# A change to a kernel

A Trainium2 kernel in Tile. Each change is traced through the code before it is run; then its result is given, and at the end why.

## The inputs

From the reference program:

~~~python
D_MODEL = 2048
BATCH = 1
SEQ = 512
DEPTH = 1
CHUNK = 64
D_MIX = D_MODEL
SB_WIDTH = D_MIX // 2
LRU_WIDTH = D_MIX - SB_WIDTH
SB_HEAD_DIM = 128
SB_HEADS = SB_WIDTH // SB_HEAD_DIM
LRU_BLOCKS = 8
LRU_BLOCK_DIM = LRU_WIDTH // LRU_BLOCKS
CONV_WIDTH = 4
LRU_C = 8.0
Q_BLOCK = 128
EPS = 1e-6
D_IN = 4 * SB_WIDTH + 2 * LRU_WIDTH
kernel_name = "hybrid_stickbreaking_rglru_block"
_drawn_inputs = setup_inputs
def setup_inputs(seed: int = 0) -> dict:
    key = jax.random.key(seed)
    ks = jax.random.split(key, 14)
    L = DEPTH
    x = jax.random.normal(ks[0], (BATCH, SEQ, D_MODEL), jnp.float32)
    norm_gain = 1.0 + 0.02 * jax.random.normal(ks[1], (L, D_MODEL), jnp.float32)
    w_in = jax.random.normal(ks[2], (L, D_MODEL, D_IN), jnp.float32) * D_MODEL ** -0.5
    q_norm_gain = 1.0 + 0.02 * jax.random.normal(ks[3], (L, SB_HEAD_DIM), jnp.float32)
    k_norm_gain = 1.0 + 0.02 * jax.random.normal(ks[4], (L, SB_HEAD_DIM), jnp.float32)
    conv_w = jax.random.normal(ks[5], (L, CONV_WIDTH, LRU_WIDTH), jnp.float32) * CONV_WIDTH ** -0.5
    conv_b = 0.01 * jax.random.normal(ks[6], (L, LRU_WIDTH), jnp.float32)
    lru_w_a = jax.random.normal(ks[7], (L, LRU_BLOCKS, LRU_BLOCK_DIM, LRU_BLOCK_DIM), jnp.float32) * LRU_BLOCK_DIM ** -0.5
    lru_b_a = 0.01 * jax.random.normal(ks[8], (L, LRU_WIDTH), jnp.float32)
    lru_w_x = jax.random.normal(ks[9], (L, LRU_BLOCKS, LRU_BLOCK_DIM, LRU_BLOCK_DIM), jnp.float32) * LRU_BLOCK_DIM ** -0.5
    lru_b_x = 0.01 * jax.random.normal(ks[10], (L, LRU_WIDTH), jnp.float32)
    u = jax.random.uniform(ks[11], (L, LRU_WIDTH), jnp.float32, minval=0.9, maxval=0.999)
    s = u ** (1.0 / LRU_C)
    lru_lambda = jnp.log(s) - jnp.log1p(-s)
    w_out = jax.random.normal(ks[12], (L, D_MIX, D_MODEL), jnp.float32) * D_MIX ** -0.5
    return {"x": x, "norm_gain": norm_gain, "w_in": w_in, "q_norm_gain": q_norm_gain,
            "k_norm_gain": k_norm_gain, "conv_w": conv_w, "conv_b": conv_b,
            "lru_w_a": lru_w_a, "lru_b_a": lru_b_a, "lru_w_x": lru_w_x, "lru_b_x": lru_b_x,
            "lru_lambda": lru_lambda, "w_out": w_out}
def setup_inputs(seed=0):
    import zlib
    import numpy as np
    out = dict(_drawn_inputs(seed))
    spreads = {}
    factors = {'norm_gain': 5.178,
     'q_norm_gain': 8.0,
     'k_norm_gain': 8.0,
     'conv_b': 8.869,
     'lru_b_a': 64.0,
     'lru_b_x': 64.0}
    for name, (base, spread) in spreads.items():
        noise = np.random.default_rng([zlib.crc32(name.encode()), seed]).standard_normal(out[name].shape)
        drawn = base * np.exp(spread * noise) if base else spread * noise
        out[name] = __import__('jax').numpy.asarray(drawn.astype(out[name].dtype))
    for name, factor in factors.items():
        out[name] = (out[name] * factor).astype(out[name].dtype)
    return out
~~~

## The kernel

This version passes the check below.

~~~python
from contextlib import ExitStack
import concourse.bass as bass
import concourse.tile as tile
from concourse import mybir
from concourse.masks import make_identity
from concourse._compat import with_exitstack
F32 = mybir.dt.float32
F32R = mybir.dt.float32r
BF16 = mybir.dt.bfloat16
U32 = mybir.dt.uint32
AF = mybir.ActivationFunctionType
ALU = mybir.AluOpType
AX = mybir.AxisListType
EPS = 1e-6
NEG = -1.0e30
@with_exitstack
def hybrid_block_kernel(ctx: ExitStack, tc: tile.TileContext, x, norm_gain, w_in, q_norm_gain,
                        k_norm_gain, conv_w, conv_b, lru_w_a, lru_b_a, lru_w_x, lru_b_x,
                        lru_lambda, w_out, out):
    nc = tc.nc
    P = 128
    S = 512
    D = 2048
    KT = D // P
    TT = S // P
    KC = 2
    x2 = x[0]
    out2 = out[0]
    w_in_v = w_in[0].rearrange("(kt p) (a s c) -> p kt a s c", p=P, a=3, s=2)
    w_out_v = w_out[0].rearrange("(kt p) n -> p kt n", p=P)
    x_v = x2.rearrange("(tt p) d -> p tt d", p=P)
    const = ctx.enter_context(tc.tile_pool(name="const", bufs=1))
    xy_pool = ctx.enter_context(tc.tile_pool(name="xy", bufs=33))
    raw_pool = ctx.enter_context(tc.tile_pool(name="raw", bufs=4))
    wsp = ctx.enter_context(tc.tile_pool(name="wsp", bufs=4))
    qk_pool = ctx.enter_context(tc.tile_pool(name="qk", bufs=2))
    v_pool = ctx.enter_context(tc.tile_pool(name="v", bufs=2))
    y_pool = ctx.enter_context(tc.tile_pool(name="y", bufs=13))
    sp_pool = ctx.enter_context(tc.tile_pool(name="sp", bufs=1))
    wk = ctx.enter_context(tc.tile_pool(name="wk", bufs=12))
    small = ctx.enter_context(tc.tile_pool(name="small", bufs=2))
    ps_mm = ctx.enter_context(tc.tile_pool(name="ps_mm", bufs=4, space=bass.MemoryType.PSUM))
    ps_z = ctx.enter_context(tc.tile_pool(name="ps_z", bufs=2, space=bass.MemoryType.PSUM))
    ps_a = ctx.enter_context(tc.tile_pool(name="ps_a", bufs=2, space=bass.MemoryType.PSUM))
    def wtile(name):
        return wk.tile([P, 516], F32, tag="wk", name=name)
    nc.scalar.preload_act_table_set("natural_log_exp_and_others")
    ident = const.tile([P, P], F32, name="ident")
    make_identity(nc, ident)
    gain = const.tile([P, KT], F32, name="gain")
    nc.gpsimd.dma_start(gain, norm_gain[0].rearrange("(kt p) -> p kt", p=P))
    qg = const.tile([P, 1], F32, name="qg")
    nc.gpsimd.dma_start(qg, q_norm_gain[0].rearrange("(p o) -> p o", o=1))
    kg = const.tile([P, 1], F32, name="kg")
    nc.gpsimd.dma_start(kg, k_norm_gain[0].rearrange("(p o) -> p o", o=1))
    cw = const.tile([P, 4, 8], F32, name="cw")
    nc.gpsimd.dma_start(cw, conv_w[0].rearrange("w (g p) -> p w g", p=P))
    pv = const.tile([P, 4, 8], F32, name="pv")
    for i, src in enumerate((conv_b, lru_b_a, lru_b_x, lru_lambda)):
        nc.gpsimd.dma_start(pv[:, i, :], src[0].rearrange("(g p) -> p g", p=P))
    epsb = const.tile([P, 1], F32, name="epsb")
    nc.gpsimd.memset(epsb, EPS)
    identb = const.tile([P, P], BF16, name="identb")
    nc.gpsimd.tensor_copy(identb, ident)
    tmpm = const.tile([P, P], F32, name="tmpm")
    nc.gpsimd.memset(tmpm, 0.0)
    nc.gpsimd.affine_select(out=tmpm, in_=tmpm, pattern=[[1, P]], compare_op=ALU.is_gt, fill=NEG,
                            base=0, channel_multiplier=-1)
    maskneg = const.tile([P, P], BF16, name="maskneg")
    nc.gpsimd.tensor_copy(maskneg, tmpm)
    tmpt = const.tile([P, P], F32, name="tmpt")
    nc.gpsimd.memset(tmpt, -1.0)
    nc.gpsimd.affine_select(out=tmpt, in_=tmpt, pattern=[[-1, P]], compare_op=ALU.is_ge, fill=0.0,
                            base=0, channel_multiplier=1)
    negtri = const.tile([P, P], F32R, name="negtri")
    nc.vector.tensor_copy(negtri, tmpt)
    ones = const.tile([P, P], F32, name="ones")
    nc.gpsimd.memset(ones, 1.0)
    onesr = const.tile([P, P], F32R, name="onesr")
    nc.vector.tensor_copy(onesr, ones)
    negones = const.tile([P, P], F32R, name="negones")
    nc.vector.tensor_scalar(out=negones, in0=ones, scalar1=-1.0, scalar2=None, op0=ALU.mult)
    nc.vector.tensor_scalar(out=kg, in0=kg, scalar1=float(P) ** -0.5, scalar2=None, op0=ALU.mult)
    cneg = const.tile([P, 8], F32, name="cneg")
    cpos = const.tile([P, 8], F32, name="cpos")
    lam = pv[:, 3, :]
    la = const.tile([P, 8], F32, name="la")
    lb = const.tile([P, 8], F32, name="lb")
    lc = const.tile([P, 8], F32, name="lc")
    nc.scalar.activation(la, lam, AF.Abs)
    nc.scalar.activation(la, la, AF.Exp, scale=-1.0)
    nc.vector.tensor_scalar(out=lb, in0=la, scalar1=2.0, scalar2=None, op0=ALU.add)
    nc.vector.reciprocal(out=lb, in_=lb)
    nc.vector.tensor_tensor(out=la, in0=la, in1=lb, op=ALU.mult)
    nc.vector.tensor_tensor(out=lb, in0=la, in1=la, op=ALU.mult)
    nc.vector.tensor_scalar(out=lc, in0=lb, scalar1=1.0 / 15, scalar2=1.0 / 13, op0=ALU.mult, op1=ALU.add)
    for k in (11, 9, 7, 5, 3, 1):
        nc.vector.tensor_tensor(out=lc, in0=lc, in1=lb, op=ALU.mult)
        nc.vector.tensor_scalar(out=lc, in0=lc, scalar1=1.0 / k, scalar2=None, op0=ALU.add)
    nc.vector.tensor_tensor(out=lc, in0=lc, in1=la, op=ALU.mult)
    nc.vector.tensor_scalar(out=lb, in0=lam, scalar1=-1.0, scalar2=0.0, op0=ALU.mult, op1=ALU.max)
    nc.vector.scalar_tensor_tensor(out=lc, in0=lc, scalar=2.0, in1=lb, op0=ALU.mult, op1=ALU.add)
    nc.vector.tensor_scalar(out=cneg, in0=lc, scalar1=-8.0, scalar2=None, op0=ALU.mult)
    nc.vector.tensor_scalar(out=cpos, in0=lc, scalar1=8.0, scalar2=None, op0=ALU.mult)
    xh, xl = [], []
    ss = const.tile([P, TT, 8], F32, name="ss")
    def load_x(c):
        t = raw_pool.tile([P, TT, 256], F32, tag="raw", name=f"x{c}")
        step = 128 if c == 0 else 256
        for o in range(0, 256, step):
            nc.sync.dma_start(t[:, :, o:o + step], x_v[:, :, c * 256 + o:c * 256 + o + step])
        return t
    def prep_x(c, xt):
        for j in range(2):
            kt = 2 * c + j
            ps = ps_a.tile([P, 512], F32, tag="a", name=f"xp{kt}")
            for tt in range(TT):
                nc.tensor.transpose(ps[:, tt * P:(tt + 1) * P],
                                    xt[:, tt, j * P:(j + 1) * P], ident)
            h = xy_pool.tile([P, S], F32R, tag="xy", name=f"xh{kt}")
            l = xy_pool.tile([P, S], F32R, tag="xy", name=f"xl{kt}")
            nc.scalar.activation(h, ps, AF.Copy, scale=gain[:, kt:kt + 1])
            nc.vector.scalar_tensor_tensor(out=l, in0=ps, scalar=gain[:, kt:kt + 1], in1=h.bitcast(F32),
                                           op0=ALU.mult, op1=ALU.subtract)
            xh.append(h)
            xl.append(l)
    def square_x(c, xt):
        for tt in range(TT):
            junk = wtile(f"sq{c}_{tt}")
            nc.scalar.activation(junk[:, 0:256], xt[:, tt, :], AF.Square,
                                 accum_out=ss[:, tt, c:c + 1])
    rtok = const.tile([P, TT], F32, name="rtok")
    rbc = const.tile([P, S], F32, name="rbc")
    def prep_rstd():
        nc.vector.tensor_reduce(out=rtok, in_=ss, axis=AX.X, op=ALU.add)
        nc.scalar.activation(rtok, rtok, AF.Ln, scale=1.0 / D, bias=epsb)
        nc.scalar.activation(rtok, rtok, AF.Exp, scale=-0.5)
        ps = ps_a.tile([P, 512], F32, tag="a", name="rps")
        for tt in range(TT):
            dg = small.tile([P, P], F32, tag="dg", name=f"dg{tt}")
            nc.vector.tensor_scalar(out=dg, in0=ident, scalar1=rtok[:, tt:tt + 1], scalar2=None, op0=ALU.mult)
            nc.tensor.matmul(ps[:, tt * P:(tt + 1) * P], lhsT=ones, rhs=dg, start=True, stop=True)
        nc.scalar.copy(rbc, ps)
    def load_w(src, name):
        t = raw_pool.tile([P, KC, 512], F32, tag="raw", name=name)
        if len(src.shape) == 4:
            for s in range(2):
                nc.sync.dma_start(t[:, :, 256 * s:256 * s + 256], src[:, :, s, :])
        else:
            nc.sync.dma_start(t, src)
        return t
    def split_w(raw, j, name):
        h = wsp.tile([P, 512], F32R, tag="wh", name=f"h{name}")
        l = wsp.tile([P, 512], F32R, tag="wl", name=f"l{name}")
        nc.scalar.copy(h, raw[:, j, :])
        nc.vector.tensor_tensor(out=l, in0=raw[:, j, :], in1=h.bitcast(F32), op=ALU.subtract)
        return h, l
    def in_group(a, p, vfirst, name, first=False):
        banks = [ps_mm.tile([P, 512], F32, tag="mm", name=f"{name}b{i}") for i in range(4)]
        NC = KT // KC
        def load(c):
            return load_w(w_in_v[:, KC * c:KC * c + KC, a, :, 256 * p:256 * p + 256], f"{name}r{c}")
        if first:
            xts, raws = [load_x(0)], [load(0)]
            prep_x(0, xts[0])
            xts.append(load_x(1))
            raws.append(load(1))
        for c in range(NC):
            raw = raws[c] if first else load(c)
            hl = [split_w(raw, j, f"{name}_{c}_{j}") for j in range(KC)]
            if first:
                square_x(c, xts[c])
                if c + 1 < NC:
                    prep_x(c + 1, xts[c + 1])
                else:
                    prep_rstd()
                if c + 2 < NC:
                    xts.append(load_x(c + 2))
                    raws.append(load(c + 2))
            for b in range(4):
                for j in range(KC):
                    kt = KC * c + j
                    st, sp = kt == 0, kt == KT - 1
                    wh, wl = hl[j]
                    if vfirst and b < 2:
                        for u in range(2):
                            tt = 2 * b + u
                            o = banks[b][:, u * 256:(u + 1) * 256]
                            ts = slice(tt * P, (tt + 1) * P)
                            s0 = st and u == 0
                            nc.tensor.matmul(o, lhsT=xh[kt][:, ts], rhs=wh[:, 0:256], start=s0, stop=False,
                                             skip_group_check=True)
                            nc.tensor.matmul(o, lhsT=xh[kt][:, ts], rhs=wl[:, 0:256], start=False, stop=False,
                                             skip_group_check=True)
                            nc.tensor.matmul(o, lhsT=xl[kt][:, ts], rhs=wh[:, 0:256], start=False, stop=sp,
                                             skip_group_check=True)
                    else:
                        cs = slice(b * P, (b + 1) * P)
                        nc.tensor.matmul(banks[b], lhsT=wh[:, cs], rhs=xh[kt], start=st, stop=False)
                        nc.tensor.matmul(banks[b], lhsT=wh[:, cs], rhs=xl[kt], start=False, stop=False)
                        nc.tensor.matmul(banks[b], lhsT=wl[:, cs], rhs=xh[kt], start=False, stop=sp)
        return banks
    qks = {}
    def qk_epilogue(bank, which, h):
        n = f"{which}{h}"
        qr = bank
        sq = wtile(f"s{n}")[:, 0:512]
        nc.scalar.activation(sq, qr, AF.Square)
        sqh = sp_pool.tile([P, S], F32R, tag="sqh", name=f"sh{n}")
        sql = sp_pool.tile([P, S], F32R, tag="sql", name=f"sl{n}")
        nc.scalar.copy(sqh, sq)
        nc.vector.tensor_tensor(out=sql, in0=sq, in1=sqh.bitcast(F32), op=ALU.subtract)
        ps = ps_a.tile([P, 512], F32, tag="a", name=f"ss{n}")
        nc.tensor.matmul(ps, lhsT=onesr, rhs=sqh, start=True, stop=False)
        nc.tensor.matmul(ps, lhsT=onesr, rhs=sql, start=False, stop=True)
        nc.scalar.activation(sq, ps, AF.Ln, scale=1.0 / P, bias=epsb)
        nc.scalar.activation(sq, sq, AF.Exp, scale=-0.5)
        g = qg if which == "q" else kg
        nc.vector.scalar_tensor_tensor(out=qr, in0=sq, scalar=g, in1=qr, op0=ALU.mult, op1=ALU.mult)
        hi = qk_pool.tile([P, S], F32R, tag=f"{which}h", name=f"{n}h")
        lo = qk_pool.tile([P, S], F32R, tag=f"{which}l", name=f"{n}l")
        nc.scalar.copy(hi, qr)
        nc.vector.tensor_tensor(out=lo, in0=qr, in1=hi.bitcast(F32), op=ALU.subtract)
        qks[n] = (hi, lo)
    def silu_sig(src, name):
        e = wtile(f"e{name}")[:, 0:512]
        nc.scalar.activation(e, src, AF.Abs)
        nc.scalar.activation(e, e, AF.Exp, scale=-1.0)
        nc.scalar.activation(e, e, AF.Ln, bias=1.0)
        nc.vector.scalar_tensor_tensor(out=e, in0=src, scalar=0.0, in1=e, op0=ALU.min, op1=ALU.subtract)
        nc.scalar.activation(e, e, AF.Exp)
        return e
    def evac(bank, name):
        g = wtile(f"v{name}")[:, 0:512]
        nc.vector.tensor_tensor(out=g, in0=bank, in1=rbc, op=ALU.mult)
        return g
    def silu_gate(g, name):
        e = silu_sig(g, name)
        nc.gpsimd.tensor_tensor(out=g, in0=g, in1=e, op=ALU.mult)
        return g
    ys = [None] * KT
    woff = [0, 512, 896, 1152]
    def attention_weights(h):
        qh, ql = qks[f"q{h}"]
        kh, kl = qks[f"k{h}"]
        wt = sp_pool.tile([P, 1280], F32, tag="w", name=f"w{h}", bufs=2)
        sps = {}
        for kb in (3, 2, 1, 0):
            q0 = 128 * kb
            n = S - q0
            off = 128 if kb == 3 else 0
            nz = n + off
            z = ps_z.tile([P, 512], F32, tag="z", name=f"z{h}_{kb}")
            ks = slice(q0, q0 + P)
            qs = slice(q0 - off, S)
            nc.tensor.matmul(z[:, 0:nz], lhsT=kh[:, ks], rhs=qh[:, qs], start=True, stop=False, skip_group_check=True)
            nc.tensor.matmul(z[:, 0:nz], lhsT=kh[:, ks], rhs=ql[:, qs], start=False, stop=False, skip_group_check=True)
            nc.tensor.matmul(z[:, 0:nz], lhsT=kl[:, ks], rhs=qh[:, qs], start=False, stop=False, skip_group_check=True)
            nc.tensor.matmul(z[:, off:off + P], lhsT=identb, rhs=maskneg, start=False, stop=True,
                             skip_group_check=True)
            zz = z[:, off:nz]
            e = wtile(f"sp{h}_{kb}")[:, 0:n]
            nc.scalar.activation(e, zz, AF.Abs)
            nc.scalar.activation(e, e, AF.Exp, scale=-1.0)
            nc.scalar.activation(e, e, AF.Ln, bias=1.0)
            nc.vector.scalar_tensor_tensor(out=e, in0=zz, scalar=0.0, in1=e, op0=ALU.max, op1=ALU.add)
            sh = sp_pool.tile([P, nz], F32R, tag=f"sh{kb}", name=f"sh{h}_{kb}")
            sl = sp_pool.tile([P, nz], F32R, tag=f"sl{kb}", name=f"sl{h}_{kb}")
            if off:
                nc.gpsimd.memset(sh[:, 0:off].bitcast(F32), 0.0)
                nc.gpsimd.memset(sl[:, 0:off].bitcast(F32), 0.0)
            nc.scalar.copy(sh[:, off:nz], e)
            nc.vector.tensor_tensor(out=sl[:, off:nz], in0=e, in1=sh[:, off:nz].bitcast(F32), op=ALU.subtract)
            sps[kb] = (sh, sl)
            for kb2 in (3, 2, 1, 0):
                if kb2 < kb:
                    continue
                sh2, sl2 = sps[kb2]
                lw = negtri if kb2 == kb else negones
                w2 = sh2.shape[-1]
                o = z[:, nz - w2:nz]
                nc.tensor.matmul(o, lhsT=lw, rhs=sh2, start=False, stop=False, skip_group_check=True)
                nc.tensor.matmul(o, lhsT=lw, rhs=sl2, start=False, stop=(kb2 == kb), skip_group_check=True)
            nc.scalar.activation(wt[:, woff[kb]:woff[kb] + n], zz, AF.Exp)
        return wt
    def attention_values(h, wt, v, gate):
        hp = h % 2
        o = ps_a.tile([P, 512], F32, tag="a", name=f"o{h}")
        for kb in range(4):
            nc.tensor.matmul(o[:, 128 * kb:512], lhsT=v[:, kb, hp * P:(hp + 1) * P],
                             rhs=wt[:, woff[kb]:woff[kb] + S - 128 * kb], start=(kb == 0), stop=(kb == 3),
                             skip_group_check=True)
        y = y_pool.tile([P, S], F32, tag="y", name=f"y{h}")
        nc.vector.tensor_tensor(out=y, in0=o, in1=gate, op=ALU.mult)
        ys[h] = y
    def lru(g, xbank, gbank):
        n = f"l{g}"
        wg = small.tile([P, 2, P], F32, tag="wg", name=f"wg{g}")
        nc.sync.dma_start(wg[:, 0, :], lru_w_a[0, g])
        nc.sync.dma_start(wg[:, 1, :], lru_w_x[0, g])
        xpad = xbank
        xc = wtile(f"xc{n}")[:, 0:512]
        nc.vector.tensor_scalar(out=xc, in0=xpad[:, 0:512], scalar1=cw[:, 0, g:g + 1], scalar2=pv[:, 0, g:g + 1],
                                op0=ALU.mult, op1=ALU.add)
        for i in range(1, 4):
            nc.vector.scalar_tensor_tensor(out=xc, in0=xpad[:, i:i + 512], scalar=cw[:, i, g:g + 1], in1=xc,
                                           op0=ALU.mult, op1=ALU.add)
        gates = []
        for i in range(2):
            ps = ps_a.tile([P, 512], F32, tag="a", name=f"gt{i}{n}")
            nc.tensor.matmul(ps, lhsT=wg[:, i, :], rhs=xc, start=True, stop=True)
            b = pv[:, 1 + i, g:g + 1]
            p = wtile(f"gp{i}{n}")[:, 0:512]
            nc.scalar.activation(p, ps, AF.Identity, bias=b)
            gates.append(silu_sig(p, f"{i}{n}"))
        r, ig = gates
        nc.gpsimd.tensor_tensor(out=ig, in0=ig, in1=xc, op=ALU.mult)
        c_pos, c_neg = cpos[:, g:g + 1], cneg[:, g:g + 1]
        t = wtile(f"t{n}")[:, 0:512]
        q = wtile(f"q{n}")[:, 0:512]
        p = wtile(f"p{n}")[:, 0:512]
        nc.vector.tensor_scalar(out=t, in0=r, scalar1=c_pos, scalar2=None, op0=ALU.mult)
        nc.scalar.activation(q, r, AF.Square, scale=c_pos)
        nc.scalar.activation(r, r, AF.Exp, scale=c_neg)
        nc.vector.scalar_tensor_tensor(out=p, in0=q, scalar=42.0, in1=q, op0=ALU.add, op1=ALU.mult)
        nc.vector.scalar_tensor_tensor(out=p, in0=p, scalar=840.0, in1=q, op0=ALU.add, op1=ALU.mult)
        nc.vector.scalar_tensor_tensor(out=p, in0=p, scalar=5040.0, in1=t, op0=ALU.add, op1=ALU.mult)
        nc.vector.scalar_tensor_tensor(out=p, in0=p, scalar=2.0 / 5040.0, in1=r, op0=ALU.mult, op1=ALU.mult)
        nc.scalar.activation(q, r, AF.Square)
        nc.vector.tensor_scalar(out=q, in0=q, scalar1=-1.0, scalar2=1.0, op0=ALU.mult, op1=ALU.add)
        nc.vector.tensor_scalar(out=t, in0=t, scalar1=0.5, scalar2=None, op0=ALU.is_lt)
        nc.vector.copy_predicated(out=q, mask=t.bitcast(U32), data=p)
        nc.vector.tensor_scalar(out=q, in0=q, scalar1=2.0 ** -62, scalar2=None, op0=ALU.max)
        nc.scalar.activation(q, q, AF.Ln)
        nc.scalar.activation(q, q, AF.Exp, scale=0.5)
        nc.vector.tensor_tensor(out=ig, in0=ig, in1=q, op=ALU.mult)
        y = y_pool.tile([P, S], F32, tag="y", name=f"y{n}")
        nc.vector.tensor_tensor_scan(out=y, data0=r, data1=ig, initial=0.0, op0=ALU.mult, op1=ALU.add)
        gate = silu_gate(gbank, n)
        nc.vector.tensor_tensor(out=y, in0=y, in1=gate, op=ALU.mult)
        ys[8 + g] = y
    def finish_vg(p, banks, wts):
        v = v_pool.tile([P, TT, 256], F32, tag="v", name=f"v{p}")
        for tt in range(TT):
            nc.scalar.activation(v[:, tt, :], banks[tt // 2][:, (tt % 2) * 256:(tt % 2) * 256 + 256], AF.Copy,
                                 scale=rtok[:, tt:tt + 1])
        gs = [evac(banks[2 + i], f"s{2 * p + i}") for i in range(2)]
        gates = [silu_gate(gs[i], f"s{2 * p + i}") for i in range(2)]
        for i in range(2):
            attention_values(2 * p + i, wts[i], v, gates[i])
    yh, yl = {}, {}
    def split_y(ks):
        for k in ks:
            h = xy_pool.tile([P, S], F32R, tag="xy", name=f"yh{k}")
            l = xy_pool.tile([P, S], F32R, tag="xy", name=f"yl{k}")
            nc.scalar.copy(h, ys[k])
            nc.vector.tensor_tensor(out=l, in0=ys[k], in1=h.bitcast(F32), op=ALU.subtract)
            yh[k], yl[k] = h, l
    for p in range(4):
        banks = in_group(0, p, False, f"qk{p}", p == 0)
        banks = [evac(banks[i], f"qk{p}_{i}") for i in range(4)]
        for i in range(2):
            qk_epilogue(banks[i], "q", 2 * p + i)
        for i in range(2):
            qk_epilogue(banks[2 + i], "k", 2 * p + i)
        wts = [attention_weights(2 * p + i) for i in range(2)]
        banks = in_group(2, p, False, f"xg{p}")
        xg = []
        for i in range(2):
            xpad = wtile(f"xpad{p}_{i}")
            nc.gpsimd.memset(xpad[:, 0:3], 0.0)
            nc.vector.tensor_tensor(out=xpad[:, 3:515], in0=banks[i], in1=rbc, op=ALU.mult)
            xg.append(xpad)
        xg += [evac(banks[2 + i], f"gl{p}_{i}") for i in range(2)]
        for i in range(2):
            lru(2 * p + i, xg[i], xg[2 + i])
        banks = in_group(1, p, True, f"vg{p}")
        finish_vg(p, banks, wts)
    split_y(range(16))
    for n in range(4):
        banks = [ps_mm.tile([P, 512], F32, tag="mm", name=f"ob{n}_{i}") for i in range(4)]
        ns = slice(n * 512, (n + 1) * 512)
        for c in range(KT // KC):
            raw = load_w(w_out_v[:, KC * c:KC * c + KC, ns], f"or{n}_{c}")
            hl = [split_w(raw, j, f"o{n}_{c}_{j}") for j in range(KC)]
            for tt in range(TT):
                ts = slice(tt * P, (tt + 1) * P)
                for j in range(KC):
                    kt = KC * c + j
                    st, sp = kt == 0, kt == KT - 1
                    wh, wl = hl[j]
                    nc.tensor.matmul(banks[tt], lhsT=yh[kt][:, ts], rhs=wh, start=st, stop=False)
                    nc.tensor.matmul(banks[tt], lhsT=yh[kt][:, ts], rhs=wl, start=False, stop=False)
                    nc.tensor.matmul(banks[tt], lhsT=yl[kt][:, ts], rhs=wh, start=False, stop=sp)
        for tt in range(TT):
            xr = wtile(f"xr{n}_{tt}")[:, 0:512]
            nc.scalar.dma_start(xr, x2[tt * P:(tt + 1) * P, ns])
            nc.vector.tensor_tensor(out=xr, in0=banks[tt], in1=xr, op=ALU.add)
            nc.sync.dma_start(out2[tt * P:(tt + 1) * P, ns], xr)
_INS = ["x", "norm_gain", "w_in", "q_norm_gain", "k_norm_gain", "conv_w", "conv_b", "lru_w_a", "lru_b_a",
        "lru_w_x", "lru_b_x", "lru_lambda", "w_out"]
_OUTS = [((1, 512, 2048), "float32")]
def kernel(**inputs):
    import numpy as _np
    import concourse.bacc as _bacc
    import concourse.tile as _tile
    from concourse import mybir as _mybir
    from concourse.bass_utils import run_bass_kernel_spmd as _run
    nc = _bacc.Bacc("TRN2", target_bir_lowering=False, num_devices=1)
    arrays, args = {}, []
    for name in _INS:
        a = _np.ascontiguousarray(inputs[name])
        arrays[f"in_{name}_dram"] = a
        args.append(nc.dram_tensor(f"in_{name}_dram", a.shape, _mybir.dt.from_np(a.dtype), kind="ExternalInput").ap())
    for i, (shape, dtype) in enumerate(_OUTS):
        dt = _mybir.dt.from_np(_np.dtype(dtype))
        args.append(nc.dram_tensor(f"out_{i}_dram", shape, dt, kind="ExternalOutput").ap())
    with _tile.TileContext(nc, schedule_with_timeline_sim=True) as tc:
        hybrid_block_kernel(tc, *args)
    r = _run(nc, [arrays], core_ids=[0])
    got = tuple(r.results[0][f"out_{i}_dram"] for i in range(len(_OUTS)))
    return got[0]
~~~

## The check

Each version is built for the chip and then run in the instruction-level simulator with its race detector on. The run must end, and the outputs must be finite and agree with the reference within bounds. A version can fail by a data race, a semaphore race, a deadlock, NaN or inf, wrong values, a read of memory that it has not written, or a refusal by the build. The simulator fills memory that was never written with NaN and refuses most reads of bytes that still belong to an earlier tile. Tile gives a tile its slot at its first write; tiles of one tag take their slots in the order in which the code first writes them, while other ready work may be reordered; a deadlock over slots is found when the kernel is built.

## Change 1, to the kernel above

~~~diff
--- before.py
+++ after.py
@@ -24,6 +24,7 @@
     KT = D // P
     TT = S // P
     KC = 2
+    order = [0, 1, 8, 9, 2, 3, 10, 11, 4, 5, 12, 13, 14, 15, 6, 7]
     x2 = x[0]
     out2 = out[0]
     w_in_v = w_in[0].rearrange("(kt p) (a s c) -> p kt a s c", p=P, a=3, s=2)
@@ -34,16 +35,18 @@
     raw_pool = ctx.enter_context(tc.tile_pool(name="raw", bufs=4))
     wsp = ctx.enter_context(tc.tile_pool(name="wsp", bufs=4))
     qk_pool = ctx.enter_context(tc.tile_pool(name="qk", bufs=2))
-    v_pool = ctx.enter_context(tc.tile_pool(name="v", bufs=2))
-    y_pool = ctx.enter_context(tc.tile_pool(name="y", bufs=13))
+    v_pool = ctx.enter_context(tc.tile_pool(name="v", bufs=1))
+    y_pool = ctx.enter_context(tc.tile_pool(name="y", bufs=4))
     sp_pool = ctx.enter_context(tc.tile_pool(name="sp", bufs=1))
-    wk = ctx.enter_context(tc.tile_pool(name="wk", bufs=12))
+    wk = ctx.enter_context(tc.tile_pool(name="wk", bufs=2))
+    dram = ctx.enter_context(tc.tile_pool(name="dram", bufs=1, space=bass.MemoryType.DRAM))
     small = ctx.enter_context(tc.tile_pool(name="small", bufs=2))
     ps_mm = ctx.enter_context(tc.tile_pool(name="ps_mm", bufs=4, space=bass.MemoryType.PSUM))
     ps_z = ctx.enter_context(tc.tile_pool(name="ps_z", bufs=2, space=bass.MemoryType.PSUM))
     ps_a = ctx.enter_context(tc.tile_pool(name="ps_a", bufs=2, space=bass.MemoryType.PSUM))
-    def wtile(name):
-        return wk.tile([P, 516], F32, tag="wk", name=name)
+    TAGS = {"ev": 8, "ae": 3, "lw": 8, "qn": 2, "se": 2}
+    def wtile(name, tag="ev"):
+        return wk.tile([P, 516], F32, tag=tag, name=name, bufs=TAGS[tag])
     nc.scalar.preload_act_table_set("natural_log_exp_and_others")
     ident = const.tile([P, P], F32, name="ident")
     make_identity(nc, ident)
@@ -62,13 +65,13 @@
     nc.gpsimd.memset(epsb, EPS)
     identb = const.tile([P, P], BF16, name="identb")
     nc.gpsimd.tensor_copy(identb, ident)
-    tmpm = const.tile([P, P], F32, name="tmpm")
+    tmpm = wtile("tmpm", "lw")[:, 0:P]
     nc.gpsimd.memset(tmpm, 0.0)
     nc.gpsimd.affine_select(out=tmpm, in_=tmpm, pattern=[[1, P]], compare_op=ALU.is_gt, fill=NEG,
                             base=0, channel_multiplier=-1)
     maskneg = const.tile([P, P], BF16, name="maskneg")
     nc.gpsimd.tensor_copy(maskneg, tmpm)
-    tmpt = const.tile([P, P], F32, name="tmpt")
+    tmpt = wtile("tmpt", "lw")[:, 0:P]
     nc.gpsimd.memset(tmpt, -1.0)
     nc.gpsimd.affine_select(out=tmpt, in_=tmpt, pattern=[[-1, P]], compare_op=ALU.is_ge, fill=0.0,
                             base=0, channel_multiplier=1)
@@ -126,7 +129,7 @@
             xl.append(l)
     def square_x(c, xt):
         for tt in range(TT):
-            junk = wtile(f"sq{c}_{tt}")
+            junk = wtile(f"sq{c}_{tt}", "lw")
             nc.scalar.activation(junk[:, 0:256], xt[:, tt, :], AF.Square,
                                  accum_out=ss[:, tt, c:c + 1])
     rtok = const.tile([P, TT], F32, name="rtok")
@@ -204,7 +207,7 @@
     def qk_epilogue(bank, which, h):
         n = f"{which}{h}"
         qr = bank
-        sq = wtile(f"s{n}")[:, 0:512]
+        sq = wtile(f"s{n}", "qn")[:, 0:512]
         nc.scalar.activation(sq, qr, AF.Square)
         sqh = sp_pool.tile([P, S], F32R, tag="sqh", name=f"sh{n}")
         sql = sp_pool.tile([P, S], F32R, tag="sql", name=f"sl{n}")
@@ -222,8 +225,8 @@
         nc.scalar.copy(hi, qr)
         nc.vector.tensor_tensor(out=lo, in0=qr, in1=hi.bitcast(F32), op=ALU.subtract)
         qks[n] = (hi, lo)
-    def silu_sig(src, name):
-        e = wtile(f"e{name}")[:, 0:512]
+    def silu_sig(src, name, tag):
+        e = wtile(f"e{name}", tag)[:, 0:512]
         nc.scalar.activation(e, src, AF.Abs)
         nc.scalar.activation(e, e, AF.Exp, scale=-1.0)
         nc.scalar.activation(e, e, AF.Ln, bias=1.0)
@@ -235,10 +238,17 @@
         nc.vector.tensor_tensor(out=g, in0=bank, in1=rbc, op=ALU.mult)
         return g
     def silu_gate(g, name):
-        e = silu_sig(g, name)
+        e = silu_sig(g, name, "se")
         nc.gpsimd.tensor_tensor(out=g, in0=g, in1=e, op=ALU.mult)
         return g
     ys = [None] * KT
+    y_dram = dram.tile([KT, P, S], F32, name="y_dram")
+    SPILL = 12
+    def finish_y(k, y):
+        if order.index(k) < SPILL:
+            nc.sync.dma_start(y_dram[k], y)
+        else:
+            ys[k] = y
     woff = [0, 512, 896, 1152]
     def attention_weights(h):
         qh, ql = qks[f"q{h}"]
@@ -259,7 +269,7 @@
             nc.tensor.matmul(z[:, off:off + P], lhsT=identb, rhs=maskneg, start=False, stop=True,
                              skip_group_check=True)
             zz = z[:, off:nz]
-            e = wtile(f"sp{h}_{kb}")[:, 0:n]
+            e = wtile(f"sp{h}_{kb}", "ae")[:, 0:n]
             nc.scalar.activation(e, zz, AF.Abs)
             nc.scalar.activation(e, e, AF.Exp, scale=-1.0)
             nc.scalar.activation(e, e, AF.Ln, bias=1.0)
@@ -292,14 +302,14 @@
                              skip_group_check=True)
         y = y_pool.tile([P, S], F32, tag="y", name=f"y{h}")
         nc.vector.tensor_tensor(out=y, in0=o, in1=gate, op=ALU.mult)
-        ys[h] = y
+        finish_y(h, y)
     def lru(g, xbank, gbank):
         n = f"l{g}"
         wg = small.tile([P, 2, P], F32, tag="wg", name=f"wg{g}")
         nc.sync.dma_start(wg[:, 0, :], lru_w_a[0, g])
         nc.sync.dma_start(wg[:, 1, :], lru_w_x[0, g])
         xpad = xbank
-        xc = wtile(f"xc{n}")[:, 0:512]
+        xc = wtile(f"xc{n}", "lw")[:, 0:512]
         nc.vector.tensor_scalar(out=xc, in0=xpad[:, 0:512], scalar1=cw[:, 0, g:g + 1], scalar2=pv[:, 0, g:g + 1],
                                 op0=ALU.mult, op1=ALU.add)
         for i in range(1, 4):
@@ -310,15 +320,15 @@
             ps = ps_a.tile([P, 512], F32, tag="a", name=f"gt{i}{n}")
             nc.tensor.matmul(ps, lhsT=wg[:, i, :], rhs=xc, start=True, stop=True)
             b = pv[:, 1 + i, g:g + 1]
-            p = wtile(f"gp{i}{n}")[:, 0:512]
+            p = wtile(f"gp{i}{n}", "lw")[:, 0:512]
             nc.scalar.activation(p, ps, AF.Identity, bias=b)
-            gates.append(silu_sig(p, f"{i}{n}"))
+            gates.append(silu_sig(p, f"{i}{n}", "lw"))
         r, ig = gates
         nc.gpsimd.tensor_tensor(out=ig, in0=ig, in1=xc, op=ALU.mult)
         c_pos, c_neg = cpos[:, g:g + 1], cneg[:, g:g + 1]
-        t = wtile(f"t{n}")[:, 0:512]
-        q = wtile(f"q{n}")[:, 0:512]
-        p = wtile(f"p{n}")[:, 0:512]
+        t = wtile(f"t{n}", "lw")[:, 0:512]
+        q = wtile(f"q{n}", "lw")[:, 0:512]
+        p = wtile(f"p{n}", "lw")[:, 0:512]
         nc.vector.tensor_scalar(out=t, in0=r, scalar1=c_pos, scalar2=None, op0=ALU.mult)
         nc.scalar.activation(q, r, AF.Square, scale=c_pos)
         nc.scalar.activation(r, r, AF.Exp, scale=c_neg)
@@ -338,7 +348,7 @@
         nc.vector.tensor_tensor_scan(out=y, data0=r, data1=ig, initial=0.0, op0=ALU.mult, op1=ALU.add)
         gate = silu_gate(gbank, n)
         nc.vector.tensor_tensor(out=y, in0=y, in1=gate, op=ALU.mult)
-        ys[8 + g] = y
+        finish_y(8 + g, y)
     def finish_vg(p, banks, wts):
         v = v_pool.tile([P, TT, 256], F32, tag="v", name=f"v{p}")
         for tt in range(TT):
@@ -351,6 +361,9 @@
     yh, yl = {}, {}
     def split_y(ks):
         for k in ks:
+            if ys[k] is None:
+                ys[k] = y_pool.tile([P, S], F32, tag="y", name=f"yr{k}")
+                nc.sync.dma_start(ys[k], y_dram[k])
             h = xy_pool.tile([P, S], F32R, tag="xy", name=f"yh{k}")
             l = xy_pool.tile([P, S], F32R, tag="xy", name=f"yl{k}")
             nc.scalar.copy(h, ys[k])
@@ -376,18 +389,19 @@
             lru(2 * p + i, xg[i], xg[2 + i])
         banks = in_group(1, p, True, f"vg{p}")
         finish_vg(p, banks, wts)
-    split_y(range(16))
+    split_y(order)
     for n in range(4):
         banks = [ps_mm.tile([P, 512], F32, tag="mm", name=f"ob{n}_{i}") for i in range(4)]
         ns = slice(n * 512, (n + 1) * 512)
         for c in range(KT // KC):
-            raw = load_w(w_out_v[:, KC * c:KC * c + KC, ns], f"or{n}_{c}")
+            k0 = order[KC * c]
+            raw = load_w(w_out_v[:, k0:k0 + KC, ns], f"or{n}_{c}")
             hl = [split_w(raw, j, f"o{n}_{c}_{j}") for j in range(KC)]
             for tt in range(TT):
                 ts = slice(tt * P, (tt + 1) * P)
                 for j in range(KC):
-                    kt = KC * c + j
-                    st, sp = kt == 0, kt == KT - 1
+                    kt = k0 + j
+                    st, sp = KC * c + j == 0, KC * c + j == KT - 1
                     wh, wl = hl[j]
                     nc.tensor.matmul(banks[tt], lhsT=yh[kt][:, ts], rhs=wh, start=st, stop=False)
                     nc.tensor.matmul(banks[tt], lhsT=yh[kt][:, ts], rhs=wl, start=False, stop=False)
~~~

### Trace

1. Hunks, in order.
 - `order` is a new list of 16 k-indices.
 - Pools: `v` goes 2→1, `y` 13→4, `wk` default 12→2; a DRAM pool is added; `wtile` takes a tag with bufs from `TAGS` (ev 8, ae 3, lw 8, qn 2, se 2).
 - `tmpm` and `tmpt` move from `const` to tag `lw`.
 - `square_x` junk goes to `lw`; the `qk_epilogue` scratch goes to `qn`.
 - `silu_sig` takes a tag, and `silu_gate` passes `se`.
 - `y_dram` [16,128,512], `SPILL = 12` and `finish_y` are added.
 - Attention scratch goes to `ae`; both `ys[...] = y` lines become `finish_y`; lru scratch goes to `lw`.
 - `split_y` reloads a spilled y into a new tile of tag `y`.
 - The final loop walks k in `order`, with start and stop by position.

2. Space, in bytes per partition, with tiles padded to 32.
 - `const` before: seven 512-byte matrices 3584, two bf16 512, rbc 2048, cw+pv+ss 384, gain 64, small ones about 288, giving 6880. After the change it is 5856.
 - xy 33×2048 = 67584; raw 16384; wsp 16384; qk 16384; v 4096; y 4×2048 = 8192.
 - sp: sqh+sql 4096, w 10240, sh/sl 2×(1024+1024+1536+2048) = 11264, giving 25600.
 - wk: 8+3+8+2+2 = 23 slots of 2080, giving 47840. small: 3072.
 - Sum: 5856+67584+49152+4096+8192+25600+47840+3072 = 211392.
 - The Trainium skill's SBUF page puts the usable size at about 208 KiB, 212992 bytes. The earlier version sums to 212064, so the change is 672 bytes smaller. Space closes.

3. `tmpm = wtile("tmpm", "lw")[:, 0:P]` is written by `memset`, then by `affine_select`, and read by the copy into `maskneg`. `tmpt` is likewise read by the `negtri` copy. Both are SBUF float32 as before, and nothing reads them later. This closes.

4. Tag `lw` has 8 slots. One `lru` call takes xc, gp0, e0, gp1, e1, t, q, p, which is exactly 8. gp0 dies when `silu_sig` has read it, so the next call's xc finds slots as the first call's tiles drain. No tile of a later call is needed to release one of an earlier call. The `square_x` junk tiles have a single writer and release at once. This closes.

5. Tag `ev` has 8 slots. Each p writes 4 qk evacuations, 2 xpad, 2 gl and 2 vg gates.
 - For p = 0 the ninth tile, the first gate in `finish_vg`, takes the slot of qk evacuation 0. That one is released after `qk_epilogue` splits it into hi and lo.
 - For p = 1 the tiles wait on `lru` and `finish_vg` of p = 0, which need nothing from p = 1.
 - The xpad columns that are read are 0..514: `xpad[:, 0:3]` by memset and 3:515 by the multiply.
 This closes.

6. Tags `ae`, `qn` and `se` hold one live tile per call, with 2 or 3 slots. In `finish_vg` two `se` tiles are taken, and each is dropped after the GpSimd multiply. With `v` at one slot, v of p+1 waits for the four matmuls per head of p, which precede it. Closed.

7. The spill. Could the reload read `y_dram[k]` before it is written? `nc.sync.dma_start(y_dram[k], y)` writes it and `nc.sync.dma_start(ys[k], y_dram[k])` reads it. The Trainium skill's DMA page says one queue does not order two such DMAs. The DRAM here is a tile of a Tile pool, whose accesses are tracked and given semaphores, so a read-after-write wait exists. Shapes are [128,512] on both sides. No read precedes its writer.

8. Which y tiles are spilled? `order.index(k) < SPILL` holds for the first twelve: 0, 1, 8, 9, 2, 3, 10, 11, 4, 5, 12, 13. Positions 12 to 15 are 14, 15, 6, 7, and those stay in `ys`.

9. Slots of tag `y`, in code order of first writes. Each p runs `lru(2p)`, `lru(2p+1)`, then `finish_vg`:
 - p = 0: y8, y9, y0, y1 fill the four slots. All are spilled; each slot frees when its outgoing DMA has read it.
 - p = 1: y10, y11, y2, y3, the same.
 - p = 2: y12, y13, y4, y5, the same.
 - p = 3: y14, y15, y6, y7 take the four slots. None is spilled, so no DMA out releases them; their remaining readers are the two lines in `split_y`, `nc.scalar.copy(h, ys[k])` and the subtract.
 After p = 3 all four slots are held.

10. `split_y(order)` begins with k = 0. `ys[0] is None`, so `ys[k] = y_pool.tile(...)` makes yr0, whose first write is the reload DMA. It needs a `y` slot. Could one come free? The holders are y14, y15, y6 and y7, and each is released only when its own `split_y` trip has read it. Those trips are numbers 12 to 15.

11. Could the trip for k = 14 run ahead, as ready work may be reordered? Its copy writes yh14, of tag `xy`. Tiles of one tag are first written in code order, so yh14 comes after yh0, yl0 and the other 22 `xy` tiles of trips 0 to 11. yh0 is written by `nc.scalar.copy(h, ys[0])`, which reads yr0. The 33 slots of `xy` do not help: the obstacle is order, not room. The cycle: yr0 waits for a `y` slot held by y14; y14 is released after yh14 and yl14 are written; yh14 waits behind yh0; yh0 waits for yr0.

12. Could yr0 instead take its slot before y14, during p = 3? yr0 follows y14, y15, y6 and y7 in the code order of tag `y`, so it cannot. As a contrast, the earlier version had 13 slots for 16 y tiles. Its y15 waited on the split of y0, whose `xy` tiles come first in their tag and whose slots come from the xh tiles freed by the last `in_group`, so no cycle formed there. Here the retained tiles are at the end of the split order and the reloads at its front.

13. The final loop: k0 takes 0, 8, 2, 10, 4, 12, 14, 6. Each is even with k0+1 next in `order`, so `w_out_v[:, k0:k0 + KC, ns]` matches `yh[kt]` for kt = k0 + j. Start falls at position 0 and stop at position 15. The arithmetic closes.

14. Weighing: space, scratch tags, spill ordering and the final accumulation hold up. The one fault is the slot cycle of steps 9 to 12. It needs no particular timing: four tiles fill four slots, and the fifth can only follow a release that stands behind it. It is met while the build schedules, before any value is computed. The forecast is that the build finds a deadlock over the `y` slots.

Verdict before the run: it deadlocks (chance of passing: 5 in 100).

### Result

The version deadlocked.

~~~text
DeadlockException: Deadlock detected!
Tile or0_6_6109 (needed by I-6110, InstDMACopy from kernel.py::153) is waiting for a slot of tag 'raw' of pool 'raw' (bufs=4); all of that tag's slots are held by or0_2_5973, or0_3_6007, or0_4_6041, or0_5_6075.
Tile ho0_2_0_5975 (needed by I-5977, InstTensorCopy from kernel.py::158) is waiting for a slot of tag 'wh' of pool 'wsp' (bufs=4); all of that tag's slots are held by ho0_0_0_5907, ho0_0_1_5911, ho0_1_0_5941, ho0_1_1_5945.
Tile yr0_5813 (needed by I-5814, InstDMACopy from kernel.py::366) is waiting for a slot of tag 'y' of pool 'y' (bufs=4); all of that tag's slots are held by y6_5804, y7_5811, yl6_5329, yl7_5386.
Tile xr2_0_6761 (needed by I-6762, InstDMACopy from kernel.py::411) is waiting for a slot of tag 'ev' of pool 'wk' (bufs=8); all of that tag's slots are held by xr0_0_6177, xr0_1_6181, xr0_2_6185, xr0_3_6189, xr1_0_6469, xr1_1_6473, xr1_2_6477, xr1_3_6481.
If the tiles on a line above must be live at the same time, raise bufs= for their tag or give some of them another tag.
  line 432, in kernel: with _tile.TileContext(nc, schedule_with_timeline_sim=True) as tc:
~~~

## Trying a fix

Steps 9 to 12 found this cycle: yr0_5813 waits on the four `y` slots, where yl6_5329 and yl7_5386 are k = 14 and 15, beside y6_5804 and y7_5811. The repair must split these retained tiles before any reload; SPILL and four buffers can stay.

~~~diff
--- before.py
+++ after.py
@@ -390,5 +390,5 @@
         banks = in_group(1, p, True, f"vg{p}")
         finish_vg(p, banks, wts)
-    split_y(order)
+    split_y(order[SPILL:] + order[:SPILL])
     for n in range(4):
         banks = [ps_mm.tile([P, 512], F32, tag="mm", name=f"ob{n}_{i}") for i in range(4)]
~~~

The retained tiles 14, 15, 6 and 7 now need no reload, so their splits free the four `y` slots for yr0 onward. Their `xy` tiles take the spare slot and those released by the last `in_group`, which needs no y. All 32 split tiles fit 33 slots, and the final loop finds them by k. Space is unchanged at 211392 bytes. The remaining risk is the DRAM round trip. Chance of passing: 92 in 100.

The patched version passed the check.

The check confirms that the new split order cures the deadlock and that the DRAM round trip agrees with the reference; the patched version was not run on a chip. "The repair must split these retained tiles before any reload" is too strong: `SPILL = 16` would retain none, though no run tried it. Spilling and four `y` slots stay; given up is splitting k = 0, the first used, first.

## Why change 1 failed

The check's rule decides the case: tiles of one tag are first written in code order, so a free `xy` slot lets no later split pass an earlier one. Before the change there were 13 `y` slots and no reloads, and `split_y(range(16))` began with y0, which already held its slot. The first split therefore never had to ask tag `y` for one.

On a chip. The build stops while the instructions are being ordered, so no program exists and nothing reaches a chip.

The trace in hindsight. Steps 9 to 11 decided it, and they hold: four kept tiles in four slots, the first reload as the next tile of the tag, and the `xy` order that stops the k = 14 split from running ahead. Two details of step 12's contrast are off. The tiles of y0's split come first only among the split tiles, since the 32 x tiles precede them in tag `xy`. And 33 `xy` slots for 32 x tiles leave one free, so in the first kernel yh0 could take that slot without waiting for an xh tile. That no cycle formed there still holds. Recounted, the space sums of step 2 agree (212064 before, 211392 after), as do the eight `lw` tiles of step 4 and the twelve spilled entries of step 8. The patched version keeps the change's other lines and passes, so the scratch tags, the DRAM round trip and the reordered accumulation hold under the check. No second fault showed.

To carry over. When tiles are spilled and reloaded through the same tag, count the tiles kept resident against its `bufs`, and check whether every slot that a reload could take is held by a tile whose last reader cannot run before that reload. A later place in the code is not enough by itself, since ready work may be reordered; here the order of first writes in tag `xy` keeps those readers behind.
